# A change to a kernel

A Trainium2 kernel in raw Bass. Each change is traced through the code before it is run; then its result is given, and at the end why.

## The inputs

From the reference program:

~~~python
D_MODEL = 1024
BATCH = 1
SEQ = 1024
DEPTH = 1
CHUNK = 64
D_MLSTM = D_MODEL // 2
D_POOL = D_MODEL - D_MLSTM
N_HEADS = 4
HEAD_DIM = D_MLSTM // N_HEADS
CONV_WIDTH = 4
POOL_WINDOWS = (2, 4, 8, 16)
N_POOL_GROUPS = len(POOL_WINDOWS)
POOL_GROUP_DIM = D_POOL // N_POOL_GROUPS
N_EXPERT_GROUPS = 4
EXPERTS_PER_GROUP = 8
N_EXPERTS = N_EXPERT_GROUPS * EXPERTS_PER_GROUP
TOP_K = 2
D_EXPERT = D_MODEL // 2
MOE_BLOCK = 128
EPS = 1e-6
COL_U = 0
COL_V = COL_U + D_MLSTM
COL_O = COL_V + D_MLSTM
COL_I = COL_O + D_MLSTM
COL_F = COL_I + N_HEADS
COL_P = COL_F + N_HEADS
IN_COLS = COL_P + D_POOL
N_MIXERS = 3
N_HEADS_2 = 16
HEAD_DIM_2 = D_MODEL // N_HEADS_2
Q_BLOCK = 128
SG_CHUNK = 128
SG_WIDTH = D_MODEL
SG_GROUPS = 8
SG_GROUP_DIM = SG_WIDTH // SG_GROUPS
CONV_WIDTH_2 = 31
D_FF = 4 * D_MODEL
N_A = (DEPTH + 2) // N_MIXERS
N_B = (DEPTH + 1) // N_MIXERS
N_C = DEPTH // N_MIXERS
_drawn_inputs = setup_inputs
def setup_inputs(seed=0):
    out = dict(first_inputs(seed))
    for name, value in second_inputs(seed + 1).items():
        if name != "x":
            out[name + "_2"] = value
    return out
def setup_inputs(seed=0):
    import zlib
    import numpy as np
    out = dict(_drawn_inputs(seed))
    spreads = {}
    factors = {'b_igate': 200.0,
     'mlstm_norm_g': 3.845,
     'b_pool': 3.77,
     'b_router_group': 4.393,
     'b_router_expert': 4.141,
     'final_g': 2.733,
     'norm_mix_2': 7.982,
     'fox_q_norm_2': 8.0,
     'fox_k_norm_2': 8.0,
     'norm_mlp_2': 8.0}
    for name, (base, spread) in spreads.items():
        noise = np.random.default_rng([zlib.crc32(name.encode()), seed]).standard_normal(out[name].shape)
        drawn = base * np.exp(spread * noise) if base else spread * noise
        out[name] = jnp.asarray(drawn.astype(out[name].dtype))
    for name, factor in factors.items():
        out[name] = (out[name] * factor).astype(out[name].dtype)
    return out
~~~

## The kernel

This version passes the check below. Parts that the changes do not touch are left out, as marked.

~~~python
from contextlib import ExitStack
import concourse.bass as bass
from concourse import mybir
F32 = mybir.dt.float32
F32R = mybir.dt.float32r
I32 = mybir.dt.int32
U32 = mybir.dt.uint32
BF16 = mybir.dt.bfloat16
ALU = mybir.AluOpType
ACT = mybir.ActivationFunctionType
X = mybir.AxisListType.X
P = 128
# ... lines 13 to 15 left out
KT = D // P
HALF = 512
# ... lines 18 to 24 left out
NE = 32
EG = 4
EPG = NE // EG
NG = EG + NE
# ... lines 29 to 34 left out
PAIRS = HF // 2
FF = 4096
FB = FF // HALF
LATE = 6 * D + 2 * P
def build(nc, a, out):
    top = ExitStack()
    with top:
# ... lines 42 to 45 left out
            def sem(name):
                sems.append(nc.alloc_semaphore(name))
                return sems[-1]
# ... lines 49 to 63 left out
        rows_dram = (nc.dram_tensor("decay_rows", [TT, HM * P], F32, kind="Internal").ap(),
                     nc.dram_tensor("inter_rows", [TT, HM * P], F32, kind="Internal").ap(),
                     nc.dram_tensor("state_decays", [1, TT * HM], F32, kind="Internal").ap())
# ... lines 67 to 69 left out
        parts = nc.dram_tensor("hidden_parts", [7, FF // (4 * P), P, 2, HALF], F32, kind="Internal").ap()
        stored = nc.alloc_semaphore("heads_stored")
        gated = nc.alloc_semaphore("w_out_gated")
        arena = (nc.sbuf_base + 31) // 32 * 32
        def place(name, kb, shape, dt=F32):
            return nc.alloc_sbuf_tensor_at(name, shape, dt, offset=arena + kb * 1024)
        grow = place("fox_gate_row", 34, [P, D])
        o_ahead = [place(f"fox_out_o_{k}", kb, [P, D]) for k, kb in enumerate((70, 78, 38, 46, 54, 62, 86))]
        w_ahead = [place(f"fox_w_out_{k}", kb, [P, D]) for k, kb in enumerate((74, 82, 42, 50, 58, 66))]
        with ExitStack() as xs:
# ... lines 80 to 89 left out
            phase(attention, x1_dram, moe_dram, x2_dram, f_dram, heads_dram, late, rows_i, gate2, w_qkv, idb, cm, stored, gated, grow, o_ahead, w_ahead, free=False)
        phase(fox_out_mlp, place, x2_dram, heads_dram, x3_dram, parts, stored, gated, grow, o_ahead, w_ahead, out)
def mixer(nc, a, sbuf, sem, psum, bank, ident, ones, mhalf, mods, x1_dram, normed_dram, moe_dram, rows_dram, chosen):
# ... lines 93 to 97 left out
    with ExitStack() as ctx:
# ... lines 99 to 125 left out
        wr = sbuf(ctx, "w_router", [P, KT, NG])
        br = sbuf(ctx, "b_router", [1, NG])
# ... lines 128 to 175 left out
        grow = wb[:, 1].rearrange("p k t -> p (k t)")
        yh, yl = wbh[:, 0], wbh[:, 1]
        gain2, shift2 = grow, zrow[:, 1, :]
# ... lines 179 to 190 left out
        c_den, c_rc, c_sq, c_se, c_rs, c_cf, c_hn, c_h, c_t1, c_y, c_bp = [sem("r_" + n) for n in
            ("den", "recip", "square", "eps", "rstd", "factor", "hn", "turned", "gated", "y", "skip")]
# ... lines 193 to 199 left out
        place = {g: i + 1 for i, g in enumerate(groups)}
# ... lines 201 to 203 left out
        until = [min(NP, sum(quota[:n + 1])) for n in range(NT)]
# ... lines 205 to 215 left out
        with nc.Block() as block:
            @block.sync
            def _(sp):
# ... lines 219 to 272 left out
                for n in range(NT):
                    if n + 2 < NT:
                        weights(n + 2)
                    if n == 0:
# ... lines 277 to 282 left out
                        sp.dma_start(wr[:, :, EG:NG], a["w_router_expert"][0].rearrange("(p k) n -> p k n", k=KT)).then_inc(d_router, 16)
                        sp.dma_start(br[:, 0:EG], a["b_router_group"]).then_inc(d_router, 16)
                        sp.dma_start(br[:, EG:NG], a["b_router_expert"]).then_inc(d_router, 16)
# ... lines 286 to 306 left out
                sp.dma_start(grow, mods[GATE_A:GATE_A + 1, :].to_broadcast([P, D])).then_inc(d_gate, 16)
# ... lines 308 to 341 left out
            def _(pool):
# ... lines 343 to 405 left out
                def gated_weights(n):
                    pool.wait_ge(d_wo[n], 16)
                    pool.tensor_tensor(wo_raw[n], wo_raw[n], grow, ALU.mult).then_inc(o_wg, 1)
# ... lines 409 to 441 left out
            def _(act):
# ... lines 443 to 463 left out
                def evac(n, hf):
# ... lines 465 to 475 left out
                    elif kind == "p":
                        ins = act.activation(pp[:, m, at], src, ACT.Copy)
                    elif kind == "o":
# ... lines 479 to 625 left out
            def _(dve):
# ... lines 627 to 770 left out
                for i in range(TT + 3):
# ... lines 772 to 817 left out
                    if 0 <= lg < TT:
                        dve.wait_ge(n_lg, lg + 1)
                        dve.tensor_copy(gl8[:, lg, 0:EG], bank[7][:, 0:EG]).then_inc(n_lc, 1)
                        dve.tensor_copy(lg_row[:], bank[7][:, EG:NG]).then_inc(n_lc, 1)
# ... lines 822 to 866 left out
            def _(pe):
# ... lines 868 to 987 left out
                for i in range(TT + 3):
# ... lines 989 to 1015 left out
                    if 0 <= lg < TT:
# ... lines 1017 to 1019 left out
                        for k in range(KT):
                            pe.matmul(bank[7][:, 0:NG], hTt[:, k, :], wr[:, k, :], start=(k == 0), stop=False)
                        pe.matmul(bank[7][:, 0:NG], ones[0:1, :], br[:], start=False, stop=True).then_inc(n_lg, 1)
# ... lines 1023 to 1062 left out
def moe(nc, a, sbuf, sem, psum, bank, ident, ones, mhalf, mods, x1_dram, normed_dram, moe_dram, late, rows_i, gate2, w_qkv, idb, cm, chosen):
    gl8, gm8, em8, oh, mem, io = chosen
    with ExitStack() as ctx:
# ... lines 1066 to 1076 left out
        with ExitStack() as c2:
# ... lines 1078 to 1083 left out
            gg = sbuf(c2, "gated", [P, DE])
# ... lines 1085 to 1120 left out
            s_sg, s_gg, s_gt, s_gh, s_gl, s_ob = [sem("b_" + n) for n in ("silu", "gated", "gatedT", "g_high", "g_low", "out_copied")]
# ... lines 1122 to 1126 left out
            grow = late[:, 0:D]
# ... lines 1128 to 1161 left out
            with nc.Block() as block:
# ... lines 1163 to 1210 left out
                def _(pool):
# ... lines 1212 to 1243 left out
                    def evacuate(n, u, left):
                        if left >= 1:
                            pool.wait_ge(s_ob, n + 2)
                            pool.tensor_tensor(ob[:, u, :], ob[:, u, :], grow, ALU.mult).then_inc(s_om, 1)
# ... lines 1248 to 1397 left out
                def _(dve):
# ... lines 1399 to 1402 left out
                    def gated(m, s):
                        dve.wait_ge(s_sg, m + 1)
                        dve.wait_ge(s_us, s * 2 + 2)
                        dve.tensor_tensor(gg[:], bank[3], sg[:], ALU.mult).then_inc(s_gg, 1)
# ... lines 1407 to 1457 left out
                    gated(0, 1)
                    low_h(1)
                    split_low(dve, "gate", 2, 0)
                    def step(n, u, left):
# ... lines 1462 to 1469 left out
                        if left >= 1:
                            gated(n + 1, up_at(n + 1))
# ... lines 1472 to 1475 left out
                        if left == 0:
# ... lines 1477 to 1479 left out
                            dve.tensor_tensor(ob[:, u, :], psum[:, 5:7, :].rearrange("p b n -> p (b n)"), grow, ALU.mult).then_inc(s_ob, 1)
# ... lines 1481 to 1486 left out
def attention(nc, a, sbuf, sem, psum, bank, ident, ones, mhalf, mods, x1_dram, moe_dram, x2_dram, f_dram, o_dram, late, rows_i, gate2, w, idb, cm, s_st, s_wg, grow, o_ahead, w_ahead):
    w_pk = a["fox_w_in_2"][0].rearrange("(p k) n -> p k n", k=KT)
    w_out = a["fox_w_out_2"][0]
    with ExitStack() as outer:
        hTh = sbuf(outer, "fox_hT_high", [P, KT, S], F32R)
        hTl = sbuf(outer, "fox_hT_low", [P, KT, S], F32R)
        with ExitStack() as c2:
            W3 = 3 * P
            QUADS = TT // 2
            NG = PAIRS * 2 * QUADS
# ... lines 1497 to 1550 left out
            s_oc, s_o, s_ah, s_wa = sem("a_out_copied"), sem("a_out_added"), sem("a_ahead"), sem("a_w_ahead")
            s_f = [sem("a_F0"), sem("a_F1")]
            heads = range(0, NG + QUADS, QUADS)
            z_block, z_batch, y_block = {}, {}, {}
            def number(n, blocks):
                for b in range(blocks if 0 <= n < NG else 0):
# ... lines 1557 to 1570 left out
            def where(n):
                i, r = divmod(n, 2 * QUADS)
                return i, r // QUADS, r % QUADS
            def probs(n, u):
                g = n % QUADS
# ... lines 1576 to 1579 left out
            with nc.Block() as block:
                @block.sync
                def _(sp):
# ... lines 1583 to 1635 left out
                    for i in range(PAIRS):
# ... lines 1637 to 1642 left out
                        if i == PAIRS - 1:
                            sp.wait_ge(s_pj, 2 * NT)
                            sp.dma_start(grow[:], mods[6 + GATE_A:7 + GATE_A, :].to_broadcast([P, D])).then_inc(s_wa, 16)
                            for k in range(6):
                                sp.dma_start(w_ahead[k][:], w_out[k * P:(k + 1) * P, :]).then_inc(s_wa, 16)
# ... lines 1648 to 1654 left out
                def _(pool):
# ... lines 1656 to 1700 left out
                    root(1)
                    root(2)
                    root(3)
                    clear_odd()
                    root(4)
                    root(5)
                    root(6)
                    root(7)
                    root(8)
# ... lines 1710 to 1718 stand in the diff
                        pe.wait_ge(s_sh, t + 1)
                        if t >= 2:
                            pe.wait_ge(s_hl, t - 1)
                        for k in range(KT):
                            ins = pe.transpose(turned[t % 2][:, k, :], xr[t % 3][:, k:D:KT], ident[:])
                        ins.then_inc(s_tr, 1)
                    def turn_forget(c):
                        pe.wait_ge(s_lz, 4 * c + 4)
                        if c >= 1:
# ... lines 1728 to 1749 left out
                    def logits(n, u):
                        if not 0 <= n < NG:
# ... lines 1752 to 1769 left out
                    def turn_probs(n, b):
                        if not 0 <= n < NG:
# ... lines 1772 to 1786 left out
                    def weigh(n, b):
                        if not 0 <= n < NG:
# ... lines 1789 to 1938 left out
                    for n in range(3 * QUADS, NG + QUADS, QUADS):
# ... lines 1940 to 1977 left out
                def _(act):
# ... lines 1979 to 1985 left out
                    def exp(n, u):
                        if not 0 <= n < NG:
# ... lines 1988 to 1992 left out
                    def high_probs(n, b):
                        if not 0 <= n < NG:
                            return
                        z, y = z_block[n, b], y_block[n, b]
                        width = HALF if b < n % QUADS else 3 * P
# ... lines 1998 to 2003 left out
                    def copy_out(n):
                        if not 0 <= n < NG:
# ... lines 2006 to 2213 left out
                    for n in range(3 * QUADS, NG + QUADS, QUADS):
# ... lines 2215 to 2250 left out
                def _(dve):
# ... lines 2252 to 2255 left out
                    def forgotten(n, u):
                        if not 0 <= n < NG:
# ... lines 2258 to 2265 left out
                        if n >= 2 and u == 0:
                            dve.wait_ge(s_t, z_block[n - 2, (n - 2) % QUADS] + 1)
# ... lines 2268 to 2271 left out
                    def inverted(n, u):
                        if not 0 <= n < NG:
# ... lines 2274 to 2277 left out
                    def share(n, u):
                        if not 0 <= n < NG:
# ... lines 2280 to 2283 left out
                    def low_probs(n, b):
                        if not 0 <= n < NG:
                            return
                        z, y = z_block[n, b], y_block[n, b]
                        width = HALF if b < n % QUADS else 3 * P
                        dve.wait_ge(s_hi, z + 1)
                        dve.tensor_tensor(pTl[:, y % 2, 0:width], bank[5 + z % 2][:, 0:width], pTh[:, y % 2, 0:width].bitcast(F32), ALU.subtract).then_inc(s_lo, 1)
                    def add_out(n):
                        if not 0 <= n < NG:
# ... lines 2293 to 2372 left out
                        dve.scalar_tensor_tensor(fr[:, 0, :], fr[:, 0, :], 0.0, fr[:, 1, :], ALU.min, ALU.subtract).then_inc(s_fm, 1)
                    def forget_sums(c):
                        dve.wait_ge(s_fm, c + 1)
                        dve.tensor_tensor_scan(fr[:, 1, :], fr[:, 0, :], fr[:, 0, :], last[:] if c else 0.0, ALU.add, ALU.bypass).then_inc(s_fs, 1)
                    def low_forget():
                        dve.wait_ge(s_wfh, 1)
                        for m in range(2):
                            ins = dve.tensor_tensor(wl[:, 4 * m:4 * m + 4, W3:W3 + HF], wf[:, 4 * m:4 * m + 4, :], wh[:, 4 * m:4 * m + 4, W3:W3 + HF].bitcast(F32), ALU.subtract)
                        ins.then_inc(s_wfl, 1)
# ... lines 2382 to 2387 stand in the diff
                    final_scaled(0)
                    first_result(1)
                    second_result(1)
                    final_scaled(1)
                    scaled_rows(0)
                    shifted_rows(0)
                    first_result(2)
                    scaled_rows(1)
# ... lines 2396 to 2601 left out
                    for n in range(3 * QUADS, NG + QUADS, QUADS):
# ... lines 2603 to 2605 left out
                        low_batch(n // 2 + 2)
                        if fresh:
                            low_weights(2 * (n // TT + 1))
                        low_probs(n - 1, 0)
                        add_out(n - 2)
                        low_probs(n - 1, 1)
                        inverted(n, 0)
                        inverted(n, 1)
                        share(n, 0)
# ... lines 2615 to 2620 stand in the diff
                        if fresh:
                            low_weights(2 * (n // TT + 1) + 1)
                        forgotten(n + 1, 1)
                        normed(n // 2 + 3)
                        inverted(n + 1, 0)
                        low_probs(n, 0)
                        add_out(n - 1)
                        share(n + 1, 0)
                        inverted(n + 1, 1)
# ... lines 2630 to 2643 left out
                        forgotten(n + 3, 0)
                        forgotten(n + 3, 1)
                        normed(n // 2 + 4)
                        low_probs(n + 2, 0)
                        add_out(n + 1)
                        low_probs(n + 2, 1)
                        inverted(n + 3, 0)
                        v_low(n + 10)
                        inverted(n + 3, 1)
# ... lines 2653 to 2658 stand in the diff
    NO = 2 * TT
    QT = TT // 2
    NCH = NB // 2
    NG = 4 * NCH
    LAST = 7 * NB - 1
    o_d = o_dram.rearrange("(k p) n -> p k n", p=P)
    w_d = a["fox_w_out_2"][0].rearrange("(k p) n -> p k n", p=P)
    w1_d = a["w_mlp_in_2"][0].rearrange("(p k) n -> p k n", k=KT)
    w2_d = a["w_mlp_out_2"][0].rearrange("(n m p) d -> m p n d", m=2, p=P)
# ... lines 2668 to 2681 left out
    w_raw = [w_ahead[k] if k < 6 else place(f"fox_w_out_{k}", 198 + 4 * (k - 6), [P, D]) for k in range(KT)]
    o_raw = [o_ahead[k] if k < 7 else place(f"fox_out_o_{k}", 186, [P, D]) for k in range(KT)]
    w1 = place("w_mlp_in", 198, [P, KT, W])
    w1m = place("w_mlp_in_second", 78, [P, KT, P])
    wsa = place("w_sums_first", 70, [P, 2, 4, P])
    wsb = place("w_sums_second", 78, [P, 2, 4, P])
    ws = place("w_sums", 38, [P, 4, 4, P])
    ring = [place(f"w_mlp_in_part{i}", kb, [P, 2, 4, P], F32R) for i, kb in enumerate((186, 190, 194, 170, 174, 178, 182, 74, 70, 78))]
    p1 = place("first_product", 34, [P, 2, HALF])
    u2, u3, u4 = [place(n, 46 + 2 * i, [P, HALF]) for i, n in enumerate(("second_sum", "third_sum", "fourth_sum"))]
    g = place("hidden", 54, [P, 2, 4, HALF])
# ... lines 2693 to 2698 stand in the diff
    tpl = [place(f"w_mlp_out_low{u}", kb, [P, 2, 2, HALF], F32R) for u, kb in enumerate((114, 162))]
    ts = [place(f"w_mlp_out_sums{u}", 38 + 8 * u, [P, 2, 2, HALF]) for u in range(2)]
    a1 = place("out_first", 170, [P, QT, HALF])
    c11 = place("out_quarter11", 178, [P, QT, HALF])
    a5 = place("out_fifth", 186, [P, QT, HALF])
    a23 = place("out_second_third", 194, [P, QT, HALF])
    v = place("out_fourth", 54, [P, QT, HALF])
    c21 = place("out_quarter21", 170, [P, QT, HALF])
    c22 = place("out_quarter22", 178, [P, QT, HALF])
    x11, x12, x22 = [place(f"x3_quarter{i}", kb, [P, QT, HALF]) for i, kb in enumerate((62, 70, 82))]
    x21 = place("x3_quarter3", 62, [P, QT, HALF])
    frow = place("mlp_gate_row", 202, [P, D])
    s_oh, s_ol, s_wh, s_wh0, s_wl, s_res, s_m = [sem("p_" + n) for n in
        ("o_high", "o_low", "w_high", "w_high_first", "w_low", "residual", "mm")]
    s_o7, s_w67, s_row = sem("p_load_o7"), [sem("p_load_w6"), sem("p_load_w7")], sem("p_rows")
    s_x, s_xst = [[sem(f"p_x_{n}{i}") for i in range(4)] for n in ("load", "store")]
    n_gain, n_sq, n_e, n_rs, n_sc, n_sh, n_t, n_tr, n_hi, n_lo = [sem("n_" + n) for n in
        ("gain", "square", "eps", "rstd", "scaled", "shifted", "sums", "turned", "high", "low")]
    s_w1, s_w1m, s_ws, s_ah, s_al = [sem("h_" + n) for n in ("w1", "w1_second", "w1_sums", "w1_high", "w1_low")]
    s_mm, s_p1, s_ev, s_rl, s_gs = [sem("h_" + n) for n in ("product", "first_copied", "evicted", "squared", "g_sums")]
    s_re = sem("h_relu")
    s_gst, s_sst = [sem("h_g_stored0"), sem("h_g_stored1")], sem("h_sums_stored")
    q_ls, q_lw = [[sem(f"q_{n}{u}") for u in range(2)] for n in ("part", "quarters")]
    q_ts, q_sh, q_sl, q_th, q_tl, q_mm = [sem("q_" + n) for n in
        ("w_sums", "part_high", "part_low", "w_high", "w_low", "product")]
    q_row, q_x, q_p1, q_p5 = sem("q_gate_row"), [sem(f"q_x{i}") for i in range(4)], sem("q_first"), sem("q_fifth")
    q_u2, q_u3, q_u4, q_c11, q_c21, q_c22, q_v, q_out, q_st = [sem("q_" + n) for n in
        ("second", "third", "fourth", "out11", "out21", "out22", "fourth_scaled", "out12", "stored")]
    order = {0: {1: 0, 2: 1, 3: 4, 7: 5, 6: 6, 5: 7, 4: 8}, 1: {1: 2, 2: 3, 6: 9, 7: 10, 4: 11, 5: 12, 3: 13}}
    for n in range(2, NB):
        order[n] = {p: 7 * n + i for i, p in enumerate((1, 2, 6, 7, 4, 5, 3))}
    first_evictions = {(0, "u2"): 1, (0, "u3"): 2, (0, "u4"): 3, (0, "c22"): 4, (0, "c12"): 5, (0, "c11"): 6, (0, "c21"): 7,
                       (1, "c11"): 8, (1, "u2"): 9, (1, "u3"): 10, (1, "c21"): 11, (1, "u4"): 12, (1, "c22"): 13, (1, "c12"): 14}
    banks = [0, 1, 2, 3, 0, 2, 4, 5, 7, 6, 4, 2, 5, 0, 1, 3, 7, 6]
    slots = [0, 1, 3, 4, 5, 6, 7, 8, 2, 9]
# ... lines 2734 to 2747 left out
    who = {c: (n, p) for n in range(NB) for p, c in order[n].items()}
# ... lines 2749 to 2754 left out
        before = [b for b in range(c) if bank_of(b) == bank_of(c)]
        return before[-1] if before else None
    def unit_before(i):
        before = [b for b in range(i) if unit_bank[b] == unit_bank[i]]
# ... lines 2759 to 2786 left out
        if n > 0:
            return 5 + 4 * (n - 1) + s
        return {2: 2, 4: 3, 3: 4, 1: 5}[s]
    def span(gc):
        return 8 * gc if gc <= 24 else 192 + 4 * (gc - 24)
    def halves(gc):
        return 2 if gc < 24 else 1
    def split_count(gc):
        return 2 * gc if gc <= 24 else 48 + gc - 24
    def quarters_of(gc):
        return ((0, 1), (0, 2, 3), (0, 1, 2, 3), (2,))[gc // NCH]
    def quarters_loaded(gc):
        return 16 * sum(len(quarters_of(x)) for x in range(gc % 2, gc + 1, 2))
    def parts_of(gc):
        return ((0, 1), (3, 4), (5, 2), (6,))[gc // NCH]
    def parts_loaded(gc):
        return 16 * sum(len(parts_of(x)) for x in range(gc % 2, gc + 1, 2))
    def sums_done(gc):
        r, c = divmod(gc, NCH)
# ... lines 2806 to 2812 stand in the diff
            def load_x(t):
                sp.dma_start(xr[x_of(t)][:], x2_dram[t * P:(t + 1) * P, :]).then_inc(s_x[x_of(t)], 16)
            def store_x(t):
                sp.wait_ge(s_res, 2 * t + 2)
                sp.dma_start(x3_dram[t * P:(t + 1) * P, :], xr[x_of(t)][:]).then_inc(s_xst[x_of(t)], 16)
            def load_w1(n):
                sp.dma_start(w1[:], w1_d[:, :, n * W:(n + 1) * W]).then_inc(s_w1, 16)
            def next_w1(n):
                if n >= NB:
                    return
                sp.wait_ge(s_al, 3 if n == 1 else 7 * (n - 1) + 5)
                sp.wait_ge(s_ws, 5 + 4 * (n - 1))
                load_w1(n)
            def store_g(n):
                c, b = divmod(n, 2)
                sp.wait_ge(s_rl, n + 1)
                sp.dma_start(parts[0, c, :, b, :], g[:, b, 0, :]).then_inc(s_gst[b], 16)
                sp.dma_start(parts[1:3, c, :, b, :].rearrange("q p t -> p q t"), g[:, b, 2:4, :]).then_inc(s_gst[b], 16)
            def store_sums(n):
                c, b = divmod(n, 2)
                sp.wait_ge(s_gs, 4 * n + 4)
# ... lines 2834 to 2852 stand in the diff
                load_parts(gc)
                load_quarters(gc)
            def load_x3(i, buf, th, h):
                sp.dma_start(buf[:], x3_dram[th * HALF:(th + 1) * HALF, h * HALF:(h + 1) * HALF].rearrange("(t p) d -> p t d", p=P)).then_inc(q_x[i], 16)
            def store_quarter(s, th, h, src):
                sp.wait_ge(s, QT + 2)
                sp.dma_start(out[0, th * HALF:(th + 1) * HALF, h * HALF:(h + 1) * HALF].rearrange("(t p) d -> p t d", p=P), src[:]).then_inc(q_st, 16)
            sp.wait_ge(s_st, 16 * PAIRS)
            sp.dma_start(w_raw[6][:], w_d[:, 6, :]).then_inc(s_w67[0], 16)
            sp.dma_start(o_raw[7][:], o_d[:, 7, :]).then_inc(s_o7, 16)
            sp.dma_start(w_raw[7][:], w_d[:, 7, :]).then_inc(s_w67[1], 16)
# ... lines 2864 to 2895 left out
            store_x(5)
            sp.wait_ge(s_xst[2], 32)
            sp.wait_ge(n_sc, 6)
            sp.dma_start(w1m[:], w1_d[:, :, W:W + P]).then_inc(s_w1m, 16)
            store_x(6)
            store_x(7)
            next_w1(1)
            next_w1(2)
# ... lines 2904 to 2931 stand in the diff
                    load_x3(1, x12, 0, 1)
                    load_x3(2, x22, 1, 1)
                if gc == 16:
                    store_quarter(q_c11, 0, 0, c11)
                    load_x3(3, x21, 1, 0)
            store_quarter(q_c21, 1, 0, c21)
            store_quarter(q_c22, 1, 1, c22)
            for t in range(QT):
                sp.wait_ge(q_out, t + 1)
                sp.dma_start(out[0, t * P:(t + 1) * P, HALF:D], v[:, t, :]).then_inc(q_st, 16)
# ... lines 2942 to 2950 stand in the diff
                pool.wait_ge(n_e, t + 1)
                pool.tensor_tensor(stat[:, t, 1:2], stat[:, t, 0:1], mhalf[:], ALU.pow).then_inc(n_rs, 1)
            def difference1(t):
                pool.wait_ge(n_sh, t + 5)
                pool.wait_ge(n_tr, unit_of["n", t] + 2)
                pool.tensor_tensor(quarter(xn[t], 0), quarter(rows_of(t + 4), 0), quarter(xn[t], 0), ALU.subtract).then_inc(n_t, 1)
            def difference3(t):
                pool.wait_ge(n_t, 4 * t + 1)
                pool.tensor_tensor(quarter(rows_of(t + 4), 0), quarter(rows_of(t + 4), 4), quarter(rows_of(t + 4), 0), ALU.subtract).then_inc(n_t, 1)
            def difference2(t):
                if t == 0:
                    pool.wait_ge(n_gain, 1)
                pool.wait_ge(n_t, 4 * t + 2)
                pool.tensor_tensor(sums_of(t), quarter(rows_of(t + 4), 4), quarter(xn[t], 0), ALU.subtract).then_inc(n_t, 1)
            def difference4(t):
                pool.wait_ge(n_t, 4 * t + 3)
                pool.tensor_tensor(quarter(xn[t], 4), sums_of(t), quarter(xn[t], 4), ALU.subtract).then_inc(n_t, 1)
# ... lines 2968 to 2973 stand in the diff
                    pool.wait_ge(n_sh, TT)
                pool.tensor_tensor(gs[:, 0, :], g[:, u, 1, :], g[:, u, 3, :], ALU.add).then_inc(s_gs, 1)
                pool.wait_ge(s_gs, 4 * n + 1)
                pool.tensor_tensor(gs[:, 1, :], gs[:, 0, :], g[:, u, 0, :], ALU.subtract).then_inc(s_gs, 1)
# ... lines 2978 to 2985 stand in the diff
            rstd(3)
            rstd(4)
            difference1(0)
            difference3(0)
            difference2(0)
            difference4(0)
            rstd(5)
            difference1(1)
# ... lines 2994 to 3004 left out
            pool.tensor_tensor(wsa[:, 0], w1[:, 0:4, P:W], w1[:, 4:8, P:W], ALU.add).then_inc(s_ws, 1)
            rstd(7)
            pool.wait_ge(s_ws, 1)
            pool.tensor_tensor(wsa[:, 1], wsa[:, 0], w1[:, 0:4, 0:P], ALU.subtract).then_inc(s_ws, 1)
            pool.wait_ge(s_ws, 2)
            pool.tensor_tensor(wsa[:, 0], w1[:, 4:8, 0:P], wsa[:, 1], ALU.subtract).then_inc(s_ws, 1)
            difference1(3)
            difference3(3)
            pool.wait_ge(s_al, made(order[1][2]))
            pool.tensor_tensor(wsb[:, 0], w1[:, 0:4, 0:P], w1[:, 0:4, P:W], ALU.subtract).then_inc(s_ws, 1)
            difference2(3)
            pool.tensor_tensor(wsb[:, 1], w1[:, 0:4, P:W], w1[:, 4:8, P:W], ALU.add).then_inc(s_ws, 1)
# ... lines 3017 to 3020 left out
        def _(pe):
# ... lines 3022 to 3057 left out
            def product(n, p):
                c = order[n][p]
                pe.wait_ge(s_al, made(c))
# ... lines 3061 to 3063 left out
                elif c < 4:
# ... lines 3065 to 3074 left out
                ins.then_inc(s_mm, 1)
            def chunk(gc):
                u, r, c = gc % 2, gc // NCH, gc % NCH
                for ij in range(halves(gc)):
                    pe.wait_ge(q_sl, split_count(gc) + ij + 1)
                    pe.wait_ge(q_tl, split_count(gc) + ij + 1)
                    for t in range(QT):
                        b = QT * ij + t
                        if gc == 0:
                            pe.wait_ge(*freed(bank_before_rounds(b)))
                        elif c == 0 and (r, ij) == (1, 0):
                            pe.wait_ge(q_p1, t + 1)
                        elif c == 0 and (r, ij) == (1, 1):
                            pe.wait_ge(q_c11, t + 1)
                        elif c == 0 and (r, ij) == (2, 0):
                            pe.wait_ge(q_p5, t + 1)
                        elif c == 0 and (r, ij) == (2, 1):
                            pe.wait_ge(q_u2, t + 1)
                        elif c == 0 and r == 3:
                            pe.wait_ge(q_u3, t + 1)
                        rows = slice(t * P, (t + 1) * P)
                        for m in range(2):
                            ins = split_mm(pe, bank[b], (sph[u][:, ij, m, rows], spl[u][:, ij, m, rows]), (tph[u][:, ij, m, :], tpl[u][:, ij, m, :]),
# ... lines 3098 to 3170 left out
            for gc in range(NG):
                chunk(gc)
        @block.scalar
        def _(act):
# ... lines 3175 to 3180 left out
            def high_w(k):
                act.wait_ge(s_wg, k + 1)
                act.activation(wh[:, k, :], w_raw[k][:], ACT.Copy).then_inc(s_wh, 1)
            def square(t):
# ... lines 3185 to 3187 left out
                else:
                    act.wait_ge(s_wg, KT)
                act.activation(junk[:], xr[x_of(t)][:], ACT.Square, accum_out=stat[:, t, 0:1]).then_inc(n_sq, 1)
            def high_unit(kind, t, i):
# ... lines 3192 to 3194 left out
                elif kind in ("b22", "t3"):
# ... lines 3196 to 3204 left out
            def slot_free(c):
                if c >= 10:
                    act.wait_ge(s_mm, c - 9)
                elif slot_of(c) == 0:
                    act.wait_ge(s_ol, KT)
                elif 3 <= slot_of(c) <= 6:
                    act.wait_ge(s_m, NO)
                elif slot_of(c) == 7:
                    act.wait_ge(s_xst[1], 48)
                    act.wait_ge(n_sc, TT)
                elif slot_of(c) == 8:
                    act.wait_ge(s_al, made(order[0][6]))
                elif slot_of(c) == 9:
                    act.wait_ge(s_al, made(order[0][5]))
            def high_part(n, p):
# ... lines 3220 to 3225 left out
                c = order[n][p]
                slot_free(c)
                act.activation(ring[slot_of(c)][:, 0], part(n, p), ACT.Copy).then_inc(s_ah, 1)
            def high_sum(n, p):
                if n >= NB:
                    return
                c, s = order[n][p], {5: 1, 6: 2, 7: 3, 3: 4}[p]
                act.wait_ge(s_ws, sums_made(n, s))
                slot_free(c)
                act.activation(ring[slot_of(c)][:, 0], summed(n, s), ACT.Copy).then_inc(s_ah, 1)
            def copy_first(n):
                c = order[n][1]
                act.wait_ge(s_mm, c + 1)
                if n >= 2:
                    act.wait_ge(s_ev, max(evicted(n - 2, "c11"), evicted(n - 2, "u2")))
                else:
                    act.wait_ge(n_sq, TT)
                act.activation(p1[:, n % 2, :], bank[bank_of(c)], ACT.Copy).then_inc(s_p1, 1)
            def relu_squared(n):
                act.wait_ge(s_ev, max(evicted(n, name) for name in ("c11", "c12", "c21", "c22")))
                act.activation(g[:, n % 2], g[:, n % 2], ACT.Relu).then_inc(s_re, 1)
                act.wait_ge(s_re, n + 1)
                act.activation(g[:, n % 2], g[:, n % 2], ACT.Square).then_inc(s_rl, 1)
            def high_hidden(gc, ij):
                u = gc % 2
                act.wait_ge(q_ls[u], parts_loaded(gc))
                if gc >= 2:
                    act.wait_ge(q_mm, span(gc - 2) + QT * ij + QT)
                elif gc == 0:
# ... lines 3255 to 3261 stand in the diff
                    act.wait_ge(q_lw[u], quarters_loaded(gc))
                else:
                    act.wait_ge(q_ts, sums_done(gc) - (1 - ij) * (gc // NCH))
                if gc >= 2:
                    act.wait_ge(q_mm, span(gc - 2) + QT * ij + QT)
                elif gc == 0:
                    act.wait_ge(s_mm, order[NB - 1][7] + 1)
                else:
                    act.wait_ge(s_mm, order[NB - 1][4] + 1)
                act.activation(tph[u][:, ij], w_split(gc, ij), ACT.Copy).then_inc(q_th, 1)
            def high_chunk(gc):
                if gc >= NG:
                    return
                for ij in range(halves(gc)):
                    high_hidden(gc, ij)
                    high_quarter(gc, ij)
# ... lines 3278 to 3344 left out
            for n in range(2, NB):
# ... lines 3346 to 3348 left out
                    high_sum(3, 6)
                relu_squared(n - 1)
                copy_first(n)
                high_sum(n + 1, 7)
                high_part(n + 1, 4)
                high_sum(n + 1, 5)
                high_sum(n + 1, 3)
                high_part(n + 2, 1)
# ... lines 3357 to 3364 stand in the diff
                    copy_round(q_p1, a1, NCH - 1)
                if gc == 2 * NCH:
# ... lines 3367 to 3372 stand in the diff
            def low_w(k):
                if k == 0:
                    dve.wait_ge(s_wh0, 1)
                else:
                    dve.wait_ge(s_wh, k)
                dve.tensor_tensor(wl[:, k, :], w_raw[k][:], wh[:, k, :].bitcast(F32), ALU.subtract).then_inc(s_wl, 1)
            def add_mix(t):
                dve.wait_ge(s_x[x_of(t)], 16 * sum(x_of(b) == x_of(t) for b in range(t + 1)))
                for hf in range(2):
# ... lines 3382 to 3405 left out
            def low_part(n, p):
                if n >= NB:
                    return
                c = order[n][p]
                dve.wait_ge(s_ah, made(c))
                high = ring[slot_of(c)][:, 0]
                dve.tensor_tensor(ring[slot_of(c)][:, 1], part(n, p), high.bitcast(F32), ALU.subtract).then_inc(s_al, 1)
            def low_sum(n, p):
                if n >= NB:
                    return
                c, s = order[n][p], {5: 1, 6: 2, 7: 3, 3: 4}[p]
                dve.wait_ge(s_ah, made(c))
                high = ring[slot_of(c)][:, 0]
                dve.tensor_tensor(ring[slot_of(c)][:, 1], summed(n, s), high.bitcast(F32), ALU.subtract).then_inc(s_al, 1)
            def w_sums(n):
# ... lines 3421 to 3426 left out
                else:
                    dve.wait_ge(s_al, 7 * n)
                base = 5 + 4 * (n - 1)
                dve.tensor_tensor(ws[:, 0], a21, a22, ALU.add).then_inc(s_ws, 1)
                dve.wait_ge(s_ws, base + 1)
                dve.tensor_tensor(ws[:, 1], ws[:, 0], a11, ALU.subtract).then_inc(s_ws, 1)
                dve.tensor_tensor(ws[:, 2], a11, a21, ALU.subtract).then_inc(s_ws, 1)
                dve.wait_ge(s_ws, base + 2)
                dve.tensor_tensor(ws[:, 3], a12, ws[:, 1], ALU.subtract).then_inc(s_ws, 1)
            def quarter_sums(gc):
                u, r = gc % 2, gc // NCH
                b11, b21, b22, b12 = [qraw[u][:, q] for q in range(4)]
                if r == 1:
                    dve.wait_ge(q_lw[u], quarters_loaded(gc))
                    dve.tensor_tensor(ts[u][:, 0], b12, b11, ALU.subtract).then_inc(q_ts, 1)
                    dve.wait_ge(q_ts, sums_done(gc) - 1)
                    dve.tensor_tensor(ts[u][:, 1], b22, ts[u][:, 0], ALU.subtract).then_inc(q_ts, 1)
                if r == 2:
                    dve.wait_ge(q_lw[u], quarters_loaded(gc))
                    dve.tensor_tensor(ts[u][:, 0], b22, b12, ALU.subtract).then_inc(q_ts, 1)
                    dve.tensor_tensor(ts[u][:, 1], b11, b21, ALU.subtract).then_inc(q_ts, 1)
                    dve.wait_ge(q_ts, sums_done(gc) - 1)
                    dve.tensor_tensor(ts[u][:, 1], ts[u][:, 1], ts[u][:, 0], ALU.add).then_inc(q_ts, 1)
            def hidden_free(n):
                if n >= 2:
                    dve.wait_ge(s_gst[n % 2], 32 * (n // 2))
                    dve.wait_ge(s_gs, 4 * (n - 1))
            def out11(n):
                dve.wait_ge(s_mm, order[n][2] + 1)
                dve.wait_ge(s_p1, n + 1)
                hidden_free(n)
                dve.tensor_tensor(g[:, n % 2, 0, :], bank[bank_of(order[n][2])], p1[:, n % 2, :], ALU.add).then_inc(s_ev, 1)
            def second(n):
                dve.wait_ge(s_mm, order[n][6] + 1)
# ... lines 3461 to 3463 left out
                dve.tensor_tensor(u2[:], bank[bank_of(order[n][6])], p1[:, n % 2, :], ALU.add).then_inc(s_ev, 1)
            def third(n):
                dve.wait_ge(s_mm, order[n][7] + 1)
                dve.wait_ge(s_ev, evicted(n, "u2"))
                dve.tensor_tensor(u3[:], bank[bank_of(order[n][7])], u2[:], ALU.add).then_inc(s_ev, 1)
            def out21(n):
                dve.wait_ge(s_mm, order[n][4] + 1)
                dve.wait_ge(s_ev, evicted(n, "u3"))
                dve.tensor_tensor(g[:, n % 2, 2, :], u3[:], bank[bank_of(order[n][4])], ALU.subtract).then_inc(s_ev, 1)
            def fourth(n):
                dve.wait_ge(s_mm, order[n][5] + 1)
                dve.wait_ge(s_ev, evicted(n, "u2"))
                dve.tensor_tensor(u4[:], bank[bank_of(order[n][5])], u2[:], ALU.add).then_inc(s_ev, 1)
            def out22(n):
                dve.wait_ge(s_ev, evicted(n, "u3"))
                dve.tensor_tensor(g[:, n % 2, 3, :], bank[bank_of(order[n][5])], u3[:], ALU.add).then_inc(s_ev, 1)
            def out12(n):
                dve.wait_ge(s_mm, order[n][3] + 1)
                dve.wait_ge(s_ev, evicted(n, "u4"))
                dve.tensor_tensor(g[:, n % 2, 1, :], bank[bank_of(order[n][3])], u4[:], ALU.add).then_inc(s_ev, 1)
# ... lines 3484 to 3490 stand in the diff
                return frow[:, h * HALF:(h + 1) * HALF].unsqueeze(1).to_broadcast([P, QT, HALF])
            def finish(dest, h, s, x, i):
                dve.wait_ge(s, QT)
                dve.tensor_tensor(dest[:], dest[:], gate_row(h), ALU.mult).then_inc(s, 1)
# ... lines 3495 to 3503 stand in the diff
            dve.scalar_tensor_tensor(gain[:], scale[:], 1.0, gain[:], ALU.add, ALU.mult).then_inc(n_gain, 1)
            dve.wait_ge(n_gain, 1)
            add_mix(0)
            add_mix(1)
            add_mix(2)
            add_mix(3)
            scaled_rows(0)
            scaled_rows(1)
# ... lines 3512 to 3610 left out
            for gc in range(2, NG + 1):
                r, c = divmod(gc, NCH)
                if gc < NG:
                    for ij in range(halves(gc)):
                        low_chunk(gc, ij)
# ... lines 3616 to 3656 left out
            for t in range(QT):
                dve.wait_ge(q_mm, span(NG - 1) + t + 1)
# ... lines 3659 to 3677 left out
~~~

## The check

Each version is built for the chip and then run in the instruction-level simulator with its race detector on. The run must end, and the outputs must be finite and agree with the reference within bounds. A version can fail by a data race, a semaphore race, a deadlock, NaN or inf, wrong values, a read of memory that it has not written, or a refusal by the build. The simulator fills memory that was never written with NaN and refuses most reads of bytes that still belong to an earlier tile. The race detector takes semaphore waits and drains, with what follows from them, as order. Queue order serves between TensorE's matmuls and transposes, except in the row-tile case below; on another engine it does not order a compute instruction's write after an earlier compute instruction's read, whatever the distance. It also counts as data races, when nothing orders them, two engines on one PSUM bank and 32-partition quadrant, reads included; two matmuls from different row tiles of one tiling mode into one bank and quadrant; and two Pool instructions in which different Q7 cores both read or both write the same 16 partitions, the cores being counted from each operand's start partition. A wait on an engine's compute instruction covers its earlier compute instructions. Most reads of SBUF or PSUM bytes last written under another tensor's name are refused, padding included.

## Change 1, to the kernel above

~~~diff
--- before.py
+++ after.py
@@ -1710,9 +1710,6 @@
                     for n in range(3 * QUADS, NG + QUADS, QUADS):
                         root(n // 2 + 3)
                         root(n // 2 + 4)
-                    pool.wait_ge(s_wa, 112)
-                    for k in range(6):
-                        pool.tensor_tensor(w_ahead[k][:], w_ahead[k][:], grow[:], ALU.mult).then_inc(s_wg, 1)
                 @block.tensor
                 def _(pe):
                     def turn_rows(t):
@@ -2382,6 +2379,9 @@
                     def query_gain():
                         dve.wait_ge(s_gain, 64)
                         dve.tensor_scalar(gq[:, 2:3], gq[:, 0:1], -DH ** -0.5, None, ALU.mult).then_inc(s_gn, 1)
+                    def gated(k):
+                        dve.wait_ge(s_wa, 112)
+                        dve.tensor_tensor(w_ahead[k][:], w_ahead[k][:], grow[:], ALU.mult).then_inc(s_wg, 1)
                     low_weights(0)
                     first_result(0)
                     second_result(0)
@@ -2615,6 +2615,8 @@
                         share(n, 1)
                         low_probs(n - 1, 2)
                         low_probs(n - 1, 3)
+                        if n == NG:
+                            gated(1)
                         v_low(n + 7)
                         sums(n // 2 + 3)
                         forgotten(n + 1, 0)
@@ -2653,6 +2655,8 @@
                         share(n + 3, 0)
                         low_probs(n + 2, 2)
                         share(n + 3, 1)
+                        if n + QUADS == NG:
+                            gated(0)
 def fox_out_mlp(nc, a, sbuf, sem, psum, bank, ident, ones, mhalf, mods, place, x2_dram, o_dram, x3_dram, parts, s_st, s_wg, grow, o_ahead, w_ahead, out):
     W = 2 * P
     NB = FF // W
@@ -2693,6 +2697,7 @@
     gs = place("hidden_sums", 82, [P, 4, HALF])
     sraw = [place(f"hidden_part{u}", 90 * u, [P, 2, 2, HALF]) for u in range(2)]
     qraw = [place(f"w_mlp_out_quarters{u}", 8 + 90 * u, [P, 4, 2, HALF]) for u in range(2)]
+    sfirst, qfirst = place("hidden_part_first", 198, [P, 2, 2, HALF]), place("w_mlp_out_first", 38, [P, 2, 2, HALF])
     sph = [place(f"hidden_part_high{u}", kb, [P, 2, 2, HALF], F32R) for u, kb in enumerate((130, 122))]
     spl = [place(f"hidden_part_low{u}", kb, [P, 2, 2, HALF], F32R) for u, kb in enumerate((154, 146))]
     tph = [place(f"w_mlp_out_high{u}", kb, [P, 2, 2, HALF], F32R) for u, kb in enumerate((24, 138))]
@@ -2806,7 +2811,11 @@
         return (0, 2 * c + 2, 2 * NCH + 3 * c + 3)[r]
     def w_split(gc, ij):
         u = gc % 2
+        if gc == 0:
+            return qfirst[:, ij]
         return (qraw[u][:, ij], ts[u][:, ij], ts[u][:, ij], qraw[u][:, 2])[gc // NCH]
+    def h_split(gc, ij):
+        return sfirst[:, ij] if gc == 0 else sraw[gc % 2][:, ij]
     with nc.Block() as block:
         @block.sync
         def _(sp):
@@ -2834,19 +2843,25 @@
                 sp.dma_start(parts[3:7, c, :, b, :].rearrange("q p t -> p q t"), gs[:]).then_inc(s_sst, 16)
             def load_parts(gc):
                 u, c = gc % 2, gc % NCH
-                if gc >= 2:
+                if gc >= 3:
                     sp.wait_ge(q_sl, split_count(gc - 1))
+                elif gc >= 1:
+                    sp.wait_ge(s_mm, order[NB - 1][1] + 1)
+                else:
+                    sp.wait_ge(s_al, 7 * NB)
                 for ij, i in enumerate(parts_of(gc)):
-                    sp.dma_start(sraw[u][:, ij], parts[i, c]).then_inc(q_ls[u], 16)
+                    sp.dma_start(h_split(gc, ij), parts[i, c]).then_inc(q_ls[u], 16)
             def load_quarters(gc):
                 u, c = gc % 2, gc % NCH
                 if NCH + 2 <= gc < 3 * NCH + 2:
                     sp.wait_ge(q_ts, sums_done(gc - 2))
-                elif gc >= 2:
+                elif gc >= 3:
                     sp.wait_ge(q_tl, split_count(gc - 1))
+                elif gc >= 1:
+                    sp.wait_ge(s_mm, order[NB - 1][2] + 1)
                 for q in quarters_of(gc):
                     m, h = ((0, 0), (1, 0), (1, 1), (0, 1))[q]
-                    sp.dma_start(qraw[u][:, q], w2_d[m, :, 2 * c:2 * c + 2, h * HALF:(h + 1) * HALF]).then_inc(q_lw[u], 16)
+                    sp.dma_start(qraw[u][:, q] if gc else qfirst[:, q], w2_d[m, :, 2 * c:2 * c + 2, h * HALF:(h + 1) * HALF]).then_inc(q_lw[u], 16)
             def load_chunk(gc):
                 if gc == NCH:
                     sp.wait_ge(s_sst, 16 * NB)
@@ -2904,28 +2919,28 @@
             store_g(0)
             next_w1(3)
             store_sums(0)
-            for n in range(2, NB):
+            for n in range(2, NB - 1):
                 store_g(n - 1)
                 next_w1(n + 2)
                 store_sums(n - 1)
-            sp.wait_ge(s_gst[0], 32)
-            sp.wait_ge(s_gst[1], 32)
-            sp.wait_ge(s_mm, order[NB - 1][1] + 1)
-            load_parts(0)
-            sp.wait_ge(s_mm, order[NB - 1][2] + 1)
-            load_quarters(0)
-            load_parts(1)
-            load_quarters(1)
+            sp.wait_ge(s_gst[0], 96)
+            sp.wait_ge(s_gst[1], 96)
+            for gc in range(3):
+                load_chunk(gc)
+            store_g(NB - 2)
+            store_sums(NB - 2)
             store_g(NB - 1)
-            store_sums(NB - 1)
-            sp.wait_ge(s_ws, 5 + 4 * (NB - 1))
+            sp.wait_ge(q_sl, 2)
             sp.dma_start(frow[:], mods[6 + GATE_F:7 + GATE_F, :].to_broadcast([P, D])).then_inc(q_row, 16)
-            for gc in range(2, NG):
+            for gc in range(3, NG):
+                if gc == 4:
+                    store_sums(NB - 1)
                 if gc == NCH - 1:
                     sp.wait_ge(s_gst[0], 16 * NB)
                     sp.wait_ge(s_gst[1], 16 * NB)
                 load_chunk(gc)
                 if gc == 7:
+                    sp.wait_ge(s_sst, 16 * NB)
                     for i in range(4):
                         sp.wait_ge(s_xst[i], (32, 48, 32, 16)[i])
                     load_x3(0, x11, 0, 0)
@@ -2942,9 +2957,6 @@
             sp.wait_ge(q_st, 16 * (3 + QT))
         @block.gpsimd
         def _(pool):
-            def gated(k):
-                pool.wait_ge(s_w67[k - 6], 16)
-                pool.tensor_tensor(w_raw[k][:], w_raw[k][:], grow[:], ALU.mult).then_inc(s_wg, 1)
             def rstd(t):
                 pool.wait_ge(n_sq, t + 1)
                 pool.tensor_scalar(stat[:, t, 0:1], stat[:, t, 0:1], 1.0 / D, EPS, ALU.mult, ALU.add).then_inc(n_e, 1)
@@ -2968,6 +2980,8 @@
             def g_sums(n):
                 u = n % 2
                 pool.wait_ge(s_rl, n + 1)
+                if n == NB - 1:
+                    pool.wait_ge(q_tl, 4)
                 if n >= 1:
                     pool.wait_ge(s_sst, 16 * n)
                 else:
@@ -2978,8 +2992,6 @@
                 pool.tensor_tensor(gs[:, 2, :], g[:, u, 0, :], g[:, u, 1, :], ALU.subtract).then_inc(s_gs, 1)
                 pool.wait_ge(s_gs, 4 * n + 2)
                 pool.tensor_tensor(gs[:, 3, :], g[:, u, 2, :], gs[:, 1, :], ALU.subtract).then_inc(s_gs, 1)
-            gated(6)
-            gated(7)
             rstd(0)
             rstd(1)
             rstd(2)
@@ -3255,7 +3267,7 @@
                     act.wait_ge(s_mm, order[NB - 1][6] + 1)
                 else:
                     act.wait_ge(s_mm, order[NB - 1][5] + 1)
-                act.activation(sph[u][:, ij], sraw[u][:, ij], ACT.Copy).then_inc(q_sh, 1)
+                act.activation(sph[u][:, ij], h_split(gc, ij), ACT.Copy).then_inc(q_sh, 1)
             def high_quarter(gc, ij):
                 u = gc % 2
                 if gc // NCH in (0, 3):
@@ -3357,8 +3369,8 @@
                 high_part(n + 2, 2)
                 high_sum(n + 2, 6)
             high_chunk(0)
+            high_chunk(1)
             relu_squared(NB - 1)
-            high_chunk(1)
             for gc in range(2, NG + 1):
                 high_chunk(gc)
                 if gc == NCH:
@@ -3367,6 +3379,10 @@
                     copy_round(q_p5, a5, 2 * NCH - 1)
         @block.vector
         def _(dve):
+            def gated(k):
+                if k >= 6:
+                    dve.wait_ge(s_w67[k - 6], 16)
+                dve.tensor_tensor(w_raw[k][:], w_raw[k][:], grow[:], ALU.mult).then_inc(s_wg, 1)
             def low_o(k):
                 dve.wait_ge(s_oh, k + 1)
                 dve.tensor_tensor(bal[:, :, k, :], o_raw[k][:].rearrange("p (h n) -> p h n", h=2), bah[:, :, k, :].bitcast(F32), ALU.subtract).then_inc(s_ol, 1)
@@ -3484,7 +3500,7 @@
             def low_chunk(gc, ij):
                 u = gc % 2
                 dve.wait_ge(q_sh, split_count(gc) + ij + 1)
-                dve.tensor_tensor(spl[u][:, ij], sraw[u][:, ij], sph[u][:, ij].bitcast(F32), ALU.subtract).then_inc(q_sl, 1)
+                dve.tensor_tensor(spl[u][:, ij], h_split(gc, ij), sph[u][:, ij].bitcast(F32), ALU.subtract).then_inc(q_sl, 1)
                 dve.wait_ge(q_th, split_count(gc) + ij + 1)
                 dve.tensor_tensor(tpl[u][:, ij], w_split(gc, ij), tph[u][:, ij].bitcast(F32), ALU.subtract).then_inc(q_tl, 1)
             def gate_row(h):
@@ -3495,9 +3511,14 @@
                 dve.wait_ge(q_x[i], 16)
                 dve.wait_ge(s, QT + 1)
                 dve.tensor_tensor(dest[:], dest[:], x[:], ALU.add).then_inc(s, 1)
-            dve.wait_ge(s_wg, 1)
+            dve.wait_ge(s_wg, 2)
             dve.tensor_copy(wh[:, 0, :], w_raw[0][:]).then_inc(s_wh0, 1)
-            for k in range(KT):
+            low_o(0)
+            low_w(0)
+            low_o(1)
+            low_w(1)
+            for k in range(2, KT):
+                gated(k)
                 low_o(k)
                 low_w(k)
             dve.wait_ge(s_row, 48)
~~~

### Trace

**Step 1, the hunks.**
- Attention, Pool: the `s_wa` wait and six `w_ahead` multiplies are removed.
- Attention, DVE: `gated(k)` is added, called with 1 at `n == NG` and with 0 at `n + QUADS == NG`.
- MLP buffers: `sfirst` (198, 8 KiB) and `qfirst` (38, 8 KiB) are added. `w_split` and `h_split` select them for chunk 0.
- SP: `load_parts` and `load_quarters` get new waits for chunks 0, 1 and 2.
- SP tail: chunks 0, 1 and 2 load together before `store_g(NB - 2)`. The `frow` load waits on `q_sl`, `store_sums(NB - 1)` moves, and an `s_sst` wait is added at gc 7.
- Pool: `gated` is removed and `g_sums(NB - 1)` gets `q_tl >= 4`.
- ACT: `high_hidden` reads `h_split`, and `high_chunk(1)` goes before `relu_squared(NB - 1)`.
- DVE: `gated(2..7)` is added, the first wait becomes `s_wg >= 2`, and `low_chunk` reads `h_split`.

**Step 2, gating moved to DVE.** D = 1024, so KT = 8, TT = 8 and QUADS = 4. PAIRS = 8 gives NG = 64 in attention. The loop runs n = 12, 16, …, 60, 64, so `gated(0)` comes at 60 and `gated(1)` at 64. One `grow` load and six weight loads give 7 × 16 = 112, the full count in `s_wa`. `s_wg` therefore reaches 2. The MLP continues with k = 2..7 up to 8, all on DVE, and `high_w(k)` still waits for `k + 1`. Products 2..5 run on an engine that has already met `s_wa >= 112`, and 6 and 7 wait on their `s_w67`. Operands are SBUF fp32, all at partition 0. Whether SP reaches the `grow` load before anything needing the last pair depends on lines 1637-1642, which are left out; `sp.wait_ge(s_pj, 2 * NT)` as printed asks only for projections. No fault shows there.

**Step 3, does `low_w(k)` read after its product?** `gated(k)` increments `s_wg`, ACT's `high_w(k)` waits for it and increments `s_wh`, and `low_w(k)` waits for `s_wh >= k`. For k = 0, `dve.wait_ge(s_wg, 2)` precedes the copy. That chain orders the read.

**Step 4, space of the new tiles.** `sfirst` covers 198-206, the bytes of `w1`. `qfirst` covers 38-46, the bytes of `ws`. NB = 16, and `sp.wait_ge(s_al, 7 * NB)` is 112, every low split. Each low split follows its ACT high split and, for sums, the `ws` tensors. So the readers of `w1` and `ws` are finished before chunk 0's DMAs. `parts_of(0)` is (0, 1) and `quarters_of(0)` is (0, 1), so both halves of each tile are written under their own names. `frow` (202-206) waits for `q_sl >= 2`, which is both halves of chunk 0. `ts[0]` (38-46) is written at gc 8 after `q_lw`, whose load waited for `q_tl >= 14`. These overlaps are ordered.

**Step 5, do chunks 1 and 2 overwrite live activations?** `sraw` lies at 0-8 and 90-98. For gc = 1 the wait on it is weakened from product 2 to product 1, since order[15] is {1:105, 2:106, …}: `s_mm >= 106` instead of 107. The unit addresses are in left-out lines. The printed reuse waits suggest pairs 90 KiB apart (`tph[0]` 24 with `tpl[0]` 114), which would make 0 and 90 the halves of one unit, but this cannot be confirmed. The quarters wait for 107 at 98-106 and 8-16.

**Step 6, the stores that chunks 0..2 read.** They need blocks 0..5. `s_gst[0]` gets 32 from each of blocks 0, 2 and 4, so 96; the odd blocks give the same. `hidden_free(n)` holds block n's writing until block n−2's stores finish, so a later store cannot fill an earlier count. The 96 is unambiguous.

**Step 7, can the waits on the load semaphores be met by the wrong increments?** `load_parts(gc)` uses `q_ls[gc % 2]`, so chunks 0 and 2 share `q_ls[0]`. Each sends two DMAs, +32. `parts_loaded(0)` is 32 and `parts_loaded(2)` is 64. Formerly chunk 2 waited for `q_sl >= split_count(1)` = 2, meaning chunk 0 was consumed. Now SP executes:
- chunk 0: wait `s_al >= 112`, two DMAs on `q_ls[0]`, two on `q_lw[0]`;
- chunk 1: waits for `s_mm` 106 and 107, DMAs on `q_ls[1]` and `q_lw[1]`;
- chunk 2: `elif gc >= 1: sp.wait_ge(s_mm, order[NB - 1][1] + 1)`, already met, then two more DMAs on `q_ls[0]` and, after 107, two on `q_lw[0]`.

Do `s_mm` values 106 or 107 imply that chunk 0 landed? They come from block 15's products, whose operands are `ring` and the activations. Nothing there waits for `q_ls`. Nor does `high_chunk(0)` on ACT come before SP's issue through any semaphore. So all four DMAs on `q_ls[0]` can be in flight together.

ACT then does `act.wait_ge(q_ls[u], parts_loaded(gc))` with 32. One DMA of chunk 0 and one of chunk 2 satisfy it while `sfirst[:, 1]` is still landing. The Trainium skill's DMA page states that completion is not FIFO per issuing engine, and that a wait on a semaphore shared by two in-flight DMAs can pass on the later one's increments. `act.wait_ge(q_lw[u], quarters_loaded(gc))`, 32 for gc 0, has the same fault. The early reading of `sfirst` or `qfirst` is a possible data race following from it.

**Step 8, chunk 3 onward.** gc = 3 waits for `q_sl >= split_count(2)` = 4, chunks 0 and 1 consumed, so `q_ls[1]` is 32 before its next pair. gc = 4 waits for 6, covering chunk 2. The ambiguity belongs to the 0 and 2 pairing alone.

**Step 9, deadlock.** SP holds `store_g(14)` behind `s_al >= 112` and `s_mm >= 107`. Does block 15 need that store? `hidden_free(15)` asks for `s_gst[1] >= 224`, blocks 1..13, and for `s_gs >= 56`, `g_sums(13)`; both come from stores issued by the loop to n = 14. `g_sums(14)` needs `s_sst >= 224`, sums 0..13, also issued. `g_sums(15)` waits for `q_tl >= 4`, which needs chunks 0 and 1; ACT now does `high_chunk(1)` before `relu_squared(15)`, and both loads precede. SP's `store_g(15)` needs `s_rl` 16, reachable. No cycle appears in the printed lines.

**Step 10, weighing.** The buffer reuse, the gating chain and the store counts are ordered where printed. The decisive fault is step 7: chunk 2's loads join chunk 0's on `q_ls[0]` and `q_lw[0]` with no consumption wait between. It holds structurally on every schedule, since no order exists. The expected outcome is a semaphore race reported at chunk 0's load waits, ahead of any data race it might produce.

Verdict before the run: it fails with a semaphore race (chance of passing: 7 in 100).

### Result

The version failed with a semaphore race.

~~~text
SemaphoreRace: Activation (I-19560) waits for semaphore $212 q_part0 >= 32, which can be met by SP (I-14893) (incremented it to 16), SP (I-14894) (incremented it to 32) and also by SP (I-14904) (incremented it to 48), SP (I-14905) (incremented it to 64): on hardware the wait may pass after either.
~~~

## Trying a fix

Step 7 found this. The message's semaphore `q_part0` is `q_ls[0]`: its increments to 16 and 32 are chunk 0's loads, those to 48 and 64 chunk 2's. Activation's wait for 32 is `high_hidden(0, 0)`'s. The same slip affects `q_lw[0]`, so chunk 2 needs both counts first.

~~~diff
--- before.py
+++ after.py
@@ -2850,4 +2850,6 @@
                 else:
                     sp.wait_ge(s_al, 7 * NB)
+                if gc == 2:
+                    sp.wait_ge(q_ls[u], parts_loaded(0))
                 for ij, i in enumerate(parts_of(gc)):
                     sp.dma_start(h_split(gc, ij), parts[i, c]).then_inc(q_ls[u], 16)
@@ -2860,4 +2862,6 @@
                 elif gc >= 1:
                     sp.wait_ge(s_mm, order[NB - 1][2] + 1)
+                if gc == 2:
+                    sp.wait_ge(q_lw[u], quarters_loaded(0))
                 for q in quarters_of(gc):
                     m, h = ((0, 0), (1, 0), (1, 1), (0, 1))[q]
~~~

Each new wait is for 32, all that chunk 0 adds, so chunk 2's increments follow those that Activation's wait counts. SP waits only for its own issued DMAs, which adds no cycle, and chunk 2 still loads before chunk 0 is consumed. The remaining risk is a hidden data race: chunk 1's parts at 90 KiB now wait for product 1 instead of product 2, and the unit addresses are left out. Chance of passing: 84 in 100.

The patched version passed the check.

The run confirms that, with both waits for 32, neither semaphore race remains and no second fault shows in the simulator; the patched version was not run on a chip. The hunks were not tried apart, so the `q_lw[0]` wait is not proven by itself. The patch cures the fault: chunks 0 to 2 keep their early place in SP's order, but on each of the two semaphores chunk 2's DMAs are issued only after chunk 0's have landed.

## Why change 1 failed

The deciding rule stands in the message and on the Trainium skill's DMA page: two DMAs in flight on one semaphore can fill each other's count. Later increments are safe once they are ordered after the wait, or after the increments that it counted.

In the passing kernel, chunk 2's parts waited for `q_sl` to reach 2 and its quarters for `q_tl` to reach 2. Both low splits of chunk 0 had then followed ACT's waits. A chip could be harmed too, since ACT could read `sfirst` or `qfirst` before it landed (not run).

The trace in hindsight. Step 7 decided it, and step 8 rightly kept the fault to chunks 0 and 2.

Step 9 is false in "both come from stores issued by the loop": `s_gs >= 56` comes from Pool's `g_sums`, 4 for each of blocks 0 to 13. Its finding of no cycle stands.

Step 5 rested on left-out unit addresses and a guess about pairs 90 KiB apart; step 2 left lines before the `grow` load open; step 7's claim about products touches partly left-out lines of `product`. The patched version keeps the 106 wait and the DVE gating, and its pass settles both for the simulator only.

To carry over. When a prefetch is issued earlier by dropping a wait on consumption, check whether its completion semaphore is still shared with a load in flight whose waiter asks for a lower count.
